# Cost-weighted placement of input-projection pieces among the attention steps, with convolution and dt step numbers derived from that placement

A Trainium2 kernel in raw Bass, reviewed for correctness before it was run.

## The reference

~~~python
import jax, jax.numpy as jnp
from jax import lax
import numpy as np
D_MODEL = 1024
BATCH = 1
SEQ = 1024
DEPTH = 1
CHUNK = 64
Q_BLOCK = 128
PLE_DIM = 256
DEEPNORM_ALPHA = (2 * DEPTH) ** 0.25
DEEPNORM_BETA = (8 * DEPTH) ** -0.25
LN_EPS = 1e-5
RMS_EPS = 1e-6
MIX_WIDTH = D_MODEL
HEAD_DIM = 64
POOL_WIDTH = MIX_WIDTH // 4
POOL_GROUPS = 4
POOL_GROUP_DIM = POOL_WIDTH // POOL_GROUPS
POOL_WINDOWS = (2, 4, 8, 16)
SSD_WIDTH = 3 * MIX_WIDTH // 8
SSD_HEADS = SSD_WIDTH // HEAD_DIM
SSD_GROUPS = 2
SSD_STATE = 128
SSD_CONV = 4
SSD_XBC_WIDTH = SSD_WIDTH + 2 * SSD_GROUPS * SSD_STATE
SB_WIDTH = MIX_WIDTH - POOL_WIDTH - SSD_WIDTH
SB_HEADS = SB_WIDTH // HEAD_DIM
COL_POOL = 0
COL_Z = COL_POOL + POOL_WIDTH
COL_XBC = COL_Z + SSD_WIDTH
COL_DT = COL_XBC + SSD_XBC_WIDTH
COL_Q = COL_DT + SSD_HEADS
COL_K = COL_Q + SB_WIDTH
COL_V = COL_K + SB_WIDTH
IN_COLS = COL_V + SB_WIDTH
D_FF = ((8 * D_MODEL // 3 + 255) // 256) * 256
FFN_CONV = 3
kernel_name = 'hybrid_pool_ssd_stickbreak_deepnorm_trunk'
def layer_norm(x, g, b):
    xf = x.astype(jnp.float32)
    mu = jnp.mean(xf, axis=-1, keepdims=True)
    var = jnp.mean(jnp.square(xf - mu), axis=-1, keepdims=True)
    y = (xf - mu) * lax.rsqrt(var + LN_EPS)
    return (y * g + b).astype(x.dtype)
def causal_depthwise_conv(x, w, b):
    k = w.shape[0]
    s_ = x.shape[1]
    xp = jnp.pad(x, ((0, 0), (k - 1, 0), (0, 0)))
    out = b
    for j in range(k):
        out = out + xp[:, j:j + s_] * w[j]
    return out
def multiscale_pool(u, w_pool, scale):
    b_, s_, _ = u.shape
    ug = u.reshape(b_, s_, POOL_GROUPS, POOL_GROUP_DIM).astype(jnp.float32)
    cs = jnp.concatenate([jnp.zeros_like(ug[:, :1]), jnp.cumsum(ug, axis=1)], axis=1)
    t = jnp.arange(s_)[:, None]
    win = jnp.array(POOL_WINDOWS, dtype=jnp.int32)[None, :]
    lo = jnp.maximum(t + 1 - win, 0)
    lower = cs[:, lo, jnp.arange(POOL_GROUPS)[None, :]]
    count = (t + 1 - lo).astype(jnp.float32)
    pooled = (cs[:, 1:] - lower) / count[..., None] - ug
    mixed = jnp.einsum('bsgc,gcd->bsgd', pooled.astype(u.dtype), w_pool)
    return mixed.reshape(b_, s_, POOL_WIDTH) * scale
def ssd_chunked_scan(xs, dt, a, bm, cm):
    b_, s_, h_, p_ = xs.shape
    c_ = s_ // CHUNK
    r_ = h_ // SSD_GROUPS
    xdt = (xs.astype(jnp.float32) * dt[..., None]).reshape(b_, c_, CHUNK, SSD_GROUPS, r_, p_)
    adt = (dt * a).reshape(b_, c_, CHUNK, SSD_GROUPS, r_)
    a_cum = jnp.cumsum(jnp.moveaxis(adt, 2, -1), axis=-1)
    bc = bm.astype(jnp.float32).reshape(b_, c_, CHUNK, SSD_GROUPS, SSD_STATE)
    cc = cm.astype(jnp.float32).reshape(b_, c_, CHUNK, SSD_GROUPS, SSD_STATE)
    causal = jnp.tril(jnp.ones((CHUNK, CHUNK), dtype=bool))
    seg = a_cum[..., :, None] - a_cum[..., None, :]
    decay = jnp.where(causal, jnp.exp(jnp.where(causal, seg, 0.0)), 0.0)
    cb = jnp.einsum('bclgn,bcsgn->bcgls', cc, bc)
    y_diag = jnp.einsum('bcgrls,bcsgrp->bclgrp', cb[:, :, :, None] * decay, xdt)
    decay_to_end = jnp.exp(a_cum[..., -1:] - a_cum)
    states = jnp.einsum('bclgn,bcgrl,bclgrp->bcgrpn', bc, decay_to_end, xdt)
    chunk_decay = jnp.exp(a_cum[..., -1])
    def carry_state(h, inp):
        st, dec = inp
        return h * dec[..., None, None] + st, h
    h0 = jnp.zeros_like(states[:, 0])
    _, h_prev = lax.scan(carry_state, h0, (jnp.moveaxis(states, 1, 0), jnp.moveaxis(chunk_decay, 1, 0)))
    h_prev = jnp.moveaxis(h_prev, 0, 1)
    y_off = jnp.einsum('bclgn,bcgrpn,bcgrl->bclgrp', cc, h_prev, jnp.exp(a_cum))
    return (y_diag + y_off).reshape(b_, s_, h_, p_)
def ssd_mixer(z, xbc, dt_raw, conv_w, conv_b, dt_bias, a_log, d_skip, norm_w):
    b_, s_, _ = xbc.shape
    xbc = jax.nn.silu(causal_depthwise_conv(xbc, conv_w, conv_b))
    xs = xbc[..., :SSD_WIDTH].reshape(b_, s_, SSD_HEADS, HEAD_DIM)
    bm = xbc[..., SSD_WIDTH:SSD_WIDTH + SSD_GROUPS * SSD_STATE].reshape(b_, s_, SSD_GROUPS, SSD_STATE)
    cm = xbc[..., SSD_WIDTH + SSD_GROUPS * SSD_STATE:].reshape(b_, s_, SSD_GROUPS, SSD_STATE)
    dt = jax.nn.softplus((dt_raw + dt_bias).astype(jnp.float32))
    a = -jnp.exp(a_log.astype(jnp.float32))
    y = ssd_chunked_scan(xs, dt, a, bm, cm) + xs.astype(jnp.float32) * d_skip[:, None]
    hg = (y.reshape(b_, s_, SSD_WIDTH) * jax.nn.silu(z.astype(jnp.float32)))
    hg = hg.reshape(b_, s_, SSD_GROUPS, SSD_WIDTH // SSD_GROUPS)
    hg = hg * lax.rsqrt(jnp.mean(jnp.square(hg), axis=-1, keepdims=True) + RMS_EPS)
    return (hg.reshape(b_, s_, SSD_WIDTH) * norm_w).astype(xbc.dtype)
def stick_breaking_attention(q, k, v):
    b_, s_, h_, d_ = q.shape
    scale = d_ ** -0.5
    outs = []
    for start in range(0, s_, Q_BLOCK):
        end = start + Q_BLOCK
        z = jnp.einsum('bqhd,bkhd->bhqk', q[:, start:end], k[:, :end]).astype(jnp.float32) * scale
        t_idx = start + jnp.arange(Q_BLOCK)[:, None]
        s_idx = jnp.arange(end)[None, :]
        strict = s_idx < t_idx
        log_not = jnp.where(strict, jax.nn.log_sigmoid(-z), 0.0)
        tail = lax.cumsum(log_not, axis=3, reverse=True) - log_not
        weights = jnp.where(strict, jnp.exp(jax.nn.log_sigmoid(z) + tail), 0.0)
        outs.append(jnp.einsum('bhqk,bkhd->bqhd', weights.astype(v.dtype), v[:, :end]))
    return jnp.concatenate(outs, axis=1)
def conv_glu_ffn(x, w_up, conv_w, conv_b, w_down):
    up = causal_depthwise_conv(x @ w_up, conv_w, conv_b)
    gate, val = up[..., :D_FF], up[..., D_FF:]
    return (jax.nn.silu(gate) * val) @ w_down
def setup_inputs(seed: int = 0) -> dict:
    key = jax.random.key(seed)
    ks = jax.random.split(key, 26)
    def nrm(k, shape, scale):
        return jax.random.normal(k, shape, jnp.float32) * scale
    dt0 = jnp.exp(jax.random.uniform(ks[6], (DEPTH, SSD_HEADS), jnp.float32, np.log(1e-3), np.log(1e-1)))
    return {
        'x': nrm(ks[0], (BATCH, SEQ, D_MODEL), 1.0),
        'p': nrm(ks[1], (DEPTH, BATCH, SEQ, PLE_DIM), 1.0),
        'w_in': nrm(ks[2], (DEPTH, D_MODEL, IN_COLS), D_MODEL ** -0.5),
        'pool_w': nrm(ks[3], (DEPTH, POOL_GROUPS, POOL_GROUP_DIM, POOL_GROUP_DIM), POOL_GROUP_DIM ** -0.5),
        'pool_scale': 1.0 + nrm(ks[4], (DEPTH, POOL_WIDTH), 0.1),
        'ssd_conv_w': nrm(ks[5], (DEPTH, SSD_CONV, SSD_XBC_WIDTH), SSD_CONV ** -0.5),
        'ssd_conv_b': nrm(ks[7], (DEPTH, SSD_XBC_WIDTH), 0.01),
        'ssd_dt_bias': dt0 + jnp.log(-jnp.expm1(-dt0)),
        'ssd_a_log': jnp.log(jax.random.uniform(ks[8], (DEPTH, SSD_HEADS), jnp.float32, 1.0, 16.0)),
        'ssd_d': 1.0 + nrm(ks[9], (DEPTH, SSD_HEADS), 0.1),
        'ssd_norm_w': 1.0 + nrm(ks[10], (DEPTH, SSD_WIDTH), 0.05),
        'w_out': nrm(ks[11], (DEPTH, MIX_WIDTH, D_MODEL), MIX_WIDTH ** -0.5 * DEEPNORM_BETA),
        'ln1_g': 1.0 + nrm(ks[12], (DEPTH, D_MODEL), 0.05),
        'ln1_b': nrm(ks[13], (DEPTH, D_MODEL), 0.01),
        'ffn_w_up': nrm(ks[14], (DEPTH, D_MODEL, 2 * D_FF), D_MODEL ** -0.5),
        'ffn_conv_w': nrm(ks[15], (DEPTH, FFN_CONV, 2 * D_FF), FFN_CONV ** -0.5),
        'ffn_conv_b': nrm(ks[16], (DEPTH, 2 * D_FF), 0.01),
        'ffn_w_down': nrm(ks[17], (DEPTH, D_FF, D_MODEL), D_FF ** -0.5 * DEEPNORM_BETA),
        'ln2_g': 1.0 + nrm(ks[18], (DEPTH, D_MODEL), 0.05),
        'ln2_b': nrm(ks[19], (DEPTH, D_MODEL), 0.01),
        'ple_w_gate': nrm(ks[20], (DEPTH, D_MODEL, D_MODEL), D_MODEL ** -0.5),
        'ple_w_proj': nrm(ks[21], (DEPTH, PLE_DIM, D_MODEL), PLE_DIM ** -0.5 * DEEPNORM_BETA),
    }
def reference(x, p, w_in, pool_w, pool_scale, ssd_conv_w, ssd_conv_b, ssd_dt_bias, ssd_a_log, ssd_d,
              ssd_norm_w, w_out, ln1_g, ln1_b, ffn_w_up, ffn_conv_w, ffn_conv_b, ffn_w_down, ln2_g, ln2_b,
              ple_w_gate, ple_w_proj):
    b_, s_, _ = x.shape
    for i in range(DEPTH):
        h = x @ w_in[i]
        pool_out = multiscale_pool(h[..., COL_POOL:COL_Z], pool_w[i], pool_scale[i])
        ssd_out = ssd_mixer(h[..., COL_Z:COL_XBC], h[..., COL_XBC:COL_DT], h[..., COL_DT:COL_Q],
                            ssd_conv_w[i], ssd_conv_b[i], ssd_dt_bias[i], ssd_a_log[i], ssd_d[i], ssd_norm_w[i])
        q = h[..., COL_Q:COL_K].reshape(b_, s_, SB_HEADS, HEAD_DIM)
        k = h[..., COL_K:COL_V].reshape(b_, s_, SB_HEADS, HEAD_DIM)
        v = h[..., COL_V:IN_COLS].reshape(b_, s_, SB_HEADS, HEAD_DIM)
        sb_out = stick_breaking_attention(q, k, v).reshape(b_, s_, SB_WIDTH)
        mix = jnp.concatenate([pool_out.astype(x.dtype), ssd_out.astype(x.dtype), sb_out.astype(x.dtype)], axis=-1) @ w_out[i]
        x = layer_norm(DEEPNORM_ALPHA * x + mix, ln1_g[i], ln1_b[i])
        ffn = conv_glu_ffn(x, ffn_w_up[i], ffn_conv_w[i], ffn_conv_b[i], ffn_w_down[i])
        ple = jax.nn.sigmoid(x @ ple_w_gate[i]) * (p[i] @ ple_w_proj[i])
        x = layer_norm(DEEPNORM_ALPHA * x + ffn + ple, ln2_g[i], ln2_b[i])
    return x
_drawn_inputs = setup_inputs
def setup_inputs(seed=0):
    import zlib
    import numpy as np
    out = dict(_drawn_inputs(seed))
    spreads = {}
    factors = {'pool_scale': 2.836,
     'ssd_conv_b': 8.0,
     'ssd_d': 2.94,
     'ssd_norm_w': 3.986,
     'ln1_b': 5.434,
     'ffn_conv_b': 8.0,
     'ln2_b': 5.693}
    for name, (base, spread) in spreads.items():
        noise = np.random.default_rng([zlib.crc32(name.encode()), seed]).standard_normal(out[name].shape)
        drawn = base * np.exp(spread * noise) if base else spread * noise
        out[name] = __import__('jax').numpy.asarray(drawn.astype(out[name].dtype))
    for name, factor in factors.items():
        out[name] = (out[name] * factor).astype(out[name].dtype)
    return out
~~~

## The kernel before

This version passed the check below.

Parts that the change does not touch are left out, as marked.

~~~python
from contextlib import ExitStack
import numpy as np
import concourse.bass as bass
from concourse import mybir
F32 = mybir.dt.float32
F32R = mybir.dt.float32r
I32 = mybir.dt.int32
SIGN = -2 ** 31
ALU = mybir.AluOpType
ACT = mybir.ActivationFunctionType
P = 128
D = 1024
S = 1024
HALF = 512
KT = D // P
MT = S // P
HEAD = 64
POOL_W = 256
SSD_W = 384
SSD_HEADS = 6
STATE = 128
CONV = 4
FF = 2816
FF_TILES = FF // P
PER_CHUNK = 2
CHUNKS = FF_TILES // PER_CHUNK
FF_CONV = 3
PLE_TILES = 2
ALPHA = 2.0 ** 0.25
LN_EPS = 1e-5
RMS_EPS = 1e-6
SCALE = HEAD ** -0.5
PAIRS = 3
BIG = 3.0e38
NEG = -3.0e4
COL_Z = POOL_W
COL_XBC = COL_Z + SSD_W
COL_DT = COL_XBC + SSD_W + 4 * STATE
COL_Q = COL_DT + SSD_HEADS
COL_K = COL_Q + 384
COL_V = COL_K + 384
H_TILES = ["x0", "x1", "x2", "B0", "B1", "C0", "C1", "z0", "z1", "z2", "p0", "p1"]
WINDOWS = [["v1", "q1", "k1", "x0", "x1", "x2"], ["v2", "q2", "k2", "B0", "B1", "C0"],
           ["dt", "C1", "z0", "z1", "z2", "p0", "p1"]]
IN_TILES = ["v0", "q0", "k0"] + [t for w in WINDOWS for t in w]
IN_COLS = {"q": COL_Q, "k": COL_K, "v": COL_V, "x": COL_XBC, "B": COL_XBC + SSD_W,
           "C": COL_XBC + SSD_W + 2 * STATE, "z": COL_Z, "p": 0}
TURNED = ["v0", "v1", "v2", "dt"]
UNITS = [("in", 0), ("in", 1)] + [("x", i) for i in range(KT)] + [("in", i) for i in range(2, len(IN_TILES))]
OUT_ORDER = [5, 6, 7, 0, 1, 3, 2, 4]
UNITS += [("out", i) for i in OUT_ORDER] + [("gate", 0), ("gate", 1)] + [("p", i) for i in range(PLE_TILES)]
UNITS += [("proj", i) for i in range(PLE_TILES)] + [("gate", i) for i in range(2, KT)]
FFN0 = len(UNITS)
UNITS += [("up", i) for i in range(4)]
for _c in range(1, CHUNKS - 1):
    UNITS += [("up", 4 * _c), ("down", 2 * _c - 2), ("down", 2 * _c - 1)] + [("up", 4 * _c + i) for i in (1, 2, 3)]
UNITS += [("up", 4 * (CHUNKS - 1) + i) for i in range(4)] + [("down", i) for i in range(FF_TILES - 4, FF_TILES)]
UNIT = {u: n for n, u in enumerate(UNITS)}
RAWS = 2
RINGS = 3
RING_OF = {}
for _n, _u in enumerate(UNITS):
    if _u[0] in ("in", "gate", "up", "down") and _n < len(UNITS) - 2:
        RING_OF[_n] = len(RING_OF)
FFN_R0 = RING_OF[FFN0]
TABLES = ["ident", "ones", "tri_le", "mask_lt", "cap_lt", "cap_le", "neg_ge", "neg_lt",
          "pool_cnt", "rms_0", "rms_1", "rms_2", "from_first", "from_last"]
STEPS = [(g, qh, kb, hd) for g in range(PAIRS) for qh in range(2)
         for kb in range(4 * qh + 3, -1, -1) for hd in range(2)]
NSTEP = len(STEPS)
PER_PAIR = NSTEP // PAIRS
def first_col(n):
    _, qh, kb, _ = STEPS[n]
    return max(0, P * kb - HALF * qh)
def on_diagonal(n):
    _, qh, kb, _ = STEPS[n]
    return kb >= 4 * qh
def ple_item(kind, j):
    return (2 * j if j > 1 else j) + (0 if kind == "gate" else 1 if j > 1 else 2)
def raw_place(n):
    return n if n < UNIT[("x", 0)] else n - KT
def projection_plan():
    p = 0
    pro = []
    for name in ("v0", "q0", "k0"):
        for h in range(2):
            pro.append(("tile", name, h, p))
            p += 1
    for h in range(2):
        pro.append(("turn", 0, h, p))
        p += 1
    by_step = []
    for g, window in enumerate(WINDOWS):
        pieces = []
        for i, name in enumerate(window):
            for h in range(2):
                it = ("tile", name, h, p)
                p += 1
                pieces += [(it, 0, 2), (it, 1, 2)]
            if name == "z2":
                pieces.append((("sums", "sums", 0, p), 0, 1))
                p += 1
            if (name[0] == "q" and i == 1) or (name == "C1" and g == 2):
                for hh in range(2):
                    pieces.append((("turn", g + 1, hh, p), 0, 1))
                    p += 1
        for s in range(PER_PAIR):
            a, b = s * len(pieces) // PER_PAIR, (s + 1) * len(pieces) // PER_PAIR
            by_step.append(pieces[a:b])
    return pro, by_step
PROLOGUE, BY_STEP = projection_plan()
PLACE = {}
for _it in PROLOGUE + [x[0] for s in BY_STEP for x in s]:
    PLACE[(_it[1], _it[2]) if _it[0] != "turn" else ("turn%d" % _it[1], _it[2])] = _it[3]
DONE_AT = [[it for it, part, parts in s if part == parts - 1] for s in BY_STEP]
STARTS = {}
for _s, _ps in enumerate(BY_STEP):
    for _it, _part, _parts in _ps:
        if _it[0] == "tile" and _it[2] == 0 and _part == 0:
            STARTS[IN_TILES.index(_it[1])] = _s
SPLIT_AT = {}
for _r in range(5, len(IN_TILES)):
    SPLIT_AT.setdefault(STARTS[_r - 2] + 1, []).append(_r)
CONV_AT = [25, 30, 38, 42, 46, 50, 56]
TAPS_AT = [(26, 27, 28), (31, 33, 34), (39, 40, 41), (43, 44, 45), (47, 48, 50), (51, 53, 54), (58, 59, 61)]
DT_AT = 57
SUMS_AT = 2 + next(s for s, d in enumerate(DONE_AT) if any(it[0] == "sums" for it in d))
GAIN_ON_VECTOR = (3, 5, 6, 7)
LAST_UP = 2 * KT + 4 * CHUNKS - 1
BY_RING = {r: n for n, r in RING_OF.items()}
QK_ORDER = [(it[1], it[2]) for it in PROLOGUE + [i for d in DONE_AT for i in d]
            if it[0] == "tile" and it[1][0] in "qk"]
TASKS = ["xt0", "xt1", "bt0", "bt1", "xt2", "xt3", "st0", "st1", "st2", "st3", "cb0", "cb1", "cu0", "cu1",
         "cu2", "cu3", "yy0", "cu4", "cu5", "yy1", "po0", "po1", "yy2", "rm0", "sp0", "sp2"]
TAIL = TASKS.index("rm0")
def task_place(name):
    pairs = [t % 4 if t < TAIL else 2 + (t - TAIL) % 2 for t in range(len(TASKS))]
    t = TASKS.index(name)
    return pairs[t], pairs[:t].count(pairs[t])
DTN = MT * SSD_HEADS
PARAM_SIZES = {"conv_w": 28, "conv_b": 7, "pool_scale": 2, "pool_inv": 2, "ssd_d": 3, "norm_w": 3, "dt_bias": DTN,
               "a_log": DTN, "ln1_g": KT, "ln1_b": KT, "ff_w": 3 * 2 * FF_TILES, "ff_b": 2 * FF_TILES}
PARAMS, N_PARAMS = {}, 0
for _k, _n in PARAM_SIZES.items():
    PARAMS[_k] = N_PARAMS
    N_PARAMS += _n
def build(nc, ctx, a, out):
    kb = 1024
    top = [2 * kb]
    def put(name, shape, dt=F32, at=None):
        size = -(-4 * int(np.prod(shape[1:])) // 32) * 32
        if at is None:
            at = top[0]
            top[0] += size
        assert at + size <= 229368, (name, at, size)
        return nc.alloc_sbuf_tensor_at(name, shape, dt, offset=at)
    def sem(name):
        return ctx.enter_context(nc.semaphore(name))
    raw = put("raw", [P, RAWS, D])
    wh = put("w_hi", [P, RINGS, D], F32R)
    wl = put("w_lo", [P, RINGS, D], F32R)
    tab = put("tables", [P, len(TABLES), P])
    neg_ge = put("neg_ge_r", [P, P], F32R)
    neg_lt = put("neg_lt_r", [P, P], F32R)
    pool_w = put("pool_w", [P, 2, P])
    par = put("params", [P, N_PARAMS])
    sm = put("small", [P, 10, DTN])
    st = put("ln_stats", [P, MT, 16])
    x0 = top[0]
    xh = put("x_hi", [P, KT, S], F32R)
    xl = put("x_lo", [P, KT, S], F32R)
    mh = put("mix_hi", [P, KT, S], F32R, x0)
    ml = put("mix_lo", [P, KT, S], F32R, x0 + 32 * kb)
    xdt = put("x_dt", [P, MT, SSD_W], F32, x0 + 2 * 4 * kb)
    xw = put("x_weighted", [P, MT, SSD_W], F32, x0 + (32 + 2 * 4) * kb)
    pa = put("pool_a", [P, S], F32, x0 + 32 * kb)
    pb = put("pool_b", [P, S], F32, x0 + 36 * kb)
    slot0 = top[0]
    def over(name, shape, first, dt=F32, of=0):
        assert first + (4 * int(np.prod(shape[1:])) + of * kb) / (4 * kb) <= 28, name
        return put(name, shape, dt, slot0 + (4 * first + of) * kb)
    stage = over("x_stage", [P, KT, S], 0)
    ht = over("h_tiles", [P, len(H_TILES), S], 1)
    sets = [13, 7]
    qh = [over("q_hi%d" % i, [P, S], sets[i], F32R) for i in range(2)]
    ql = [over("q_lo%d" % i, [P, S], sets[i] + 1, F32R) for i in range(2)]
    kh = [over("k_hi%d" % i, [P, S], sets[i] + 2, F32R) for i in range(2)]
    kl = [over("k_lo%d" % i, [P, S], sets[i] + 3, F32R) for i in range(2)]
    vn = [over("v_nat%d" % i, [P, MT, P], sets[i] + 4) for i in range(2)]
    vt = over("v_t", [P, S], 12)
    zs = over("z_scaled", [P, 3, HALF], 18)
    sph = over("sp_hi", [P, 3, HALF], 18, F32R, 6)
    spl = over("sp_lo", [P, 3, HALF], 18, F32R, 12)
    na = over("abs_z", [P, 2, HALF], 18, F32, 18)
    u = over("weights", [P, 2, HALF], 18, F32, 22)
    sp = over("softplus", [P, HALF], 18, F32, 26)
    sb = over("sb_out", [P, PAIRS, S], 25)
    cv = over("conv", [P, 7, S], 0)
    bn = over("b_natural", [P, 2, MT, P], 13)
    hs = over("states", [P, MT, SSD_W], 15)
    cb = over("cb", [P, 2, S], 18)
    wt = [over("decayed%d" % i, [P, 2, S], (20, 25)[i]) for i in range(2)]
    ce = [over("c_scaled%d" % i, [P, 2, S], (22, 13)[i]) for i in range(2)]
    tmp = over("tmp", [P, S], 24)
    out_slots = {5: (25, 26), 6: (27, 13), 7: (14, 11), 0: (12, 15), 1: (16, 17), 2: (18, 19), 3: (20, 21),
                 4: (22, 23)}
    oh = [over("wo_hi%d" % k, [P, D], out_slots[k][0], F32R) for k in range(KT)]
    ol = [over("wo_lo%d" % k, [P, D], out_slots[k][1], F32R) for k in range(KT)]
    acc = over("acc", [P, KT, S], 0)
    yn = over("y_nat", [P, 2, D], 8)
    xn = over("x_nat", [P, D], 10)
    ph = over("p_hi", [P, PLE_TILES, S], 11, F32R)
    pl = over("p_lo", [P, PLE_TILES, S], 13, F32R)
    pwh = over("proj_hi", [P, PLE_TILES, D], 15, F32R)
    pwl = over("proj_lo", [P, PLE_TILES, D], 17, F32R)
    sig = over("sigmoid", [P, 2, S], 19)
    hh = over("h_hi", [P, PER_CHUNK, S], 11, F32R)
    hl = over("h_lo", [P, PER_CHUNK, S], 13, F32R)
    cf = over("conv_ff", [P, 2, S], 21)
    hf = over("h_ff", [P, S], 24)
    lng = over("ln2_gain", [P, D], 8)
    lnb = over("ln2_bias", [P, D], 9)
    on = over("o_norm", [P, 4, D], 24)
    h2h = over("last_h_hi", [P, PER_CHUNK, S], 15, F32R)
    h2l = over("last_h_lo", [P, PER_CHUNK, S], 17, F32R)
    last_w = [[over("last_w%d%d" % (i, j), [P, D], s_, F32R) for j, s_ in enumerate(at)]
              for i, at in enumerate(((10, 23), (19, 20)))]
    ps = ctx.enter_context(nc.psum_tensor("ps", [P, 8, HALF], F32))
    def two(i):
        return ps[:, 2 * i:2 * i + 2, :].rearrange("p b n -> p (b n)")
    def table(name):
        return tab[:, TABLES.index(name), :]
    def param(name, i=0, n=1):
        c = PARAMS[name] + i
        return par[:, c:c + n]
    const_in = sem("const_in")
    const_r = sem("const_r")
    x_raw = [sem("x_raw%d" % i) for i in range(KT)]
    raw_in = [sem("raw_in%d" % i) for i in range(RAWS)]
    hi_done = sem("hi_done")
    split_done = sem("split_done")
    barrier = sem("barrier")
    p_full = sem("p_full")
    p_free = [sem("p_free%d" % i) for i in range(2)]
    qk_hi = sem("qk_hi")
    z_full, zs_done = sem("z_full"), sem("zs_done")
    e_done, l_done, lo_done = sem("e_done"), sem("l_done"), sem("lo_done")
    tri_full, u_done, w_done, av_done = sem("tri_full"), sem("u_done"), sem("w_done"), sem("av_done")
    o_out = sem("o_out")
    dve_chain = sem("dve_chain")
    pool_chain = sem("pool_chain")
    dt_v = sem("dt_v")
    dt_a = sem("dt_a")
    tap_done, conv_done, silu_done = sem("tap_done"), sem("conv_done"), sem("silu_done")
    d_full = sem("d_full")
    d_free = [sem("d_free%d" % i) for i in range(4)]
    decay_done = sem("decay_done")
    arg_done, wexp_done, wt_done = sem("arg_done"), sem("wexp_done"), sem("wt_done")
    xdt_done = sem("xdt_done")
    xw_done = sem("xw_done")
    hg_done, sq_done, nrm_done = sem("hg_done"), sem("sq_done"), sem("nrm_done")
    var_done, sqrt_done = sem("var_done"), sem("sqrt_done")
    rms_done = sem("rms_done")
    mixh = sem("mix_hi_done")
    ssd_split = sem("ssd_split")
    sb_split = sem("sb_split")
    pool_sum = sem("pool_sum")
    pool_scaled = sem("pool_scaled")
    pooled = sem("pooled")
    x_in, y_full, y_read, v_eps, v_sqrt = sem("x_in"), sem("y_full"), sem("y_read"), sem("v_eps"), sem("v_sqrt")
    y_norm, t_full, x1_done, x1_split = sem("y_norm"), sem("t_full"), sem("x1_done"), sem("x1_split")
    u_full, u_free, sig_done = sem("u_full"), sem("u_free"), sem("sig_done")
    tap_ff, tap_mid, silu_ff, prod_mid, h_done = (
        sem("tap_ff"), sem("tap_mid"), sem("silu_ff"), sem("prod_mid"), sem("h_done"))
    dn_full, dn_added = sem("dn_full"), sem("dn_added")
    half_full, half_tap, half_mid, half_conv, half_done = (
        sem("half_full"), sem("half_tap"), sem("half_mid"), sem("half_conv"), sem("half_done"))
    ln_in, o_full, o_eps, o_sqrt, o_aff, o_nrm, o_gain, o_bias = (
        sem("ln_in"), sem("o_full"), sem("o_eps"), sem("o_sqrt"), sem("o_aff"), sem("o_nrm"), sem("o_gain"),
        sem("o_bias"))
    o_last = sem("o_last")
    stored = [sem("stored%d" % i) for i in range(4)]
    def meet(eng, k):
        eng.drain().then_inc(barrier, 1)
        eng.wait_ge(barrier, 4 * k)
    def wait_evacuated(eng, p):
        eng.wait_ge(p_free[p % 2], p // 2 + 1)
    def bank_of(p):
        return ps[:, p if p < 4 else p % 2, :]
    def unit_place(n, lo):
        kind, i = UNITS[n]
        if kind == "x":
            return (xl if lo else xh)[:, i, :]
        if kind == "out":
            return (ol if lo else oh)[i][:, :]
        if kind == "p":
            return (pl if lo else ph)[:, i, :]
        if kind == "proj":
            return (pwl if lo else pwh)[:, i, :]
        if n not in RING_OF:
            return last_w[n - (len(UNITS) - 2)][int(lo)][:, :]
        return (wl if lo else wh)[:, RING_OF[n] % RINGS, :]
    def wait_ring_free(eng, n, it=0):
        if n not in RING_OF or RING_OF[n] < RINGS:
            return
        kind, i = UNITS[BY_RING[RING_OF[n] - RINGS]]
        if kind == "in":
            eng.wait_ge(p_full, PLACE[(IN_TILES[i], 1)] + 1)
        elif kind == "gate":
            eng.wait_ge(u_full, ple_item("gate", i) + 1)
        elif kind == "up":
            eng.wait_ge(u_full, 2 * KT + i + 1 + 4 * it)
        else:
            eng.wait_ge(dn_full, 16 * (i // 2 + 1) + 16 * it)
    def unit_raw(n):
        return stage[:, UNITS[n][1], :] if UNITS[n][0] == "x" else raw[:, n % RAWS, :]
    def hi(n, it=0):
        if UNITS[n][0] == "x":
            nc.scalar.wait_ge(x_raw[UNITS[n][1]], 16)
        else:
            nc.scalar.wait_ge(raw_in[n % RAWS], 16 * (raw_place(n) // RAWS + 1) + 16 * 6 // RAWS * it)
        wait_ring_free(nc.scalar, n, it)
        nc.scalar.activation(unit_place(n, False), unit_raw(n), ACT.Copy).then_inc(hi_done, 1)
    def lo(n, it=0, eng=nc.vector):
        eng.wait_ge(hi_done, n + 1 + 6 * it)
        eng.tensor_tensor(unit_place(n, True), unit_raw(n), unit_place(n, False).bitcast(F32),
# ... lines 327 to 333 left out
    def _(eng):
# ... lines 335 to 367 left out
        with eng.Fori(0, CHUNKS - 2) as it:
            for j in range(6):
# ... lines 370 to 373 left out
                eng.dma_start(raw[:, n % RAWS, :], src).then_inc(raw_in[n % RAWS], 16)
        for n in range(len(UNITS) - 8, len(UNITS)):
            load(n)
        for m in range(MT):
# ... lines 378 to 385 left out
    def _(eng):
# ... lines 387 to 391 left out
        def piece(it, part, parts):
            kind, name, h, p = it
            bank = bank_of(p)
            if part == 0 and p >= 4:
                wait_evacuated(eng, p - 2 if p >= 6 else p - 4)
            if kind == "tile":
                i = IN_TILES.index(name)
                n = UNIT[("in", i)]
                slot = RING_OF[n] % RINGS
                if part == 0 and h == 0:
                    eng.wait_ge(split_done, n + 1)
                for kt in range(part * KT // parts, (part + 1) * KT // parts):
                    c = slice(kt * P, (kt + 1) * P)
                    s_ = slice(h * HALF, (h + 1) * HALF)
                    if name == "dt":
                        mm(bank, wh[:, slot, c], xh[:, kt, s_], start=kt == 0, stop=False)
                        last = mm(bank, wh[:, slot, c], xl[:, kt, s_], start=False, stop=kt == KT - 1)
                    else:
                        last = three(bank, wh[:, slot, c], wl[:, slot, c], xh[:, kt, s_], xl[:, kt, s_],
                                     kt == 0, kt == KT - 1)
            elif kind == "turn":
                for hh_ in range(2):
                    wait_evacuated(eng, PLACE[(TURNED[name], hh_)])
# ... lines 415 to 423 left out
        def z_scores(n):
            g, q_half, key, hd = STEPS[n]
            if n % PER_PAIR == 0:
                for name in ("q%d" % g, "k%d" % g):
                    for h in range(2):
# ... lines 429 to 432 left out
            kc = slice(key * P, (key + 1) * P)
            c0 = first_col(n)
            qc = slice(q_half * HALF + c0, (q_half + 1) * HALF)
            s_ = g % 2
            three(ps[:, 2 + n % 2, c0:], kh[s_][r, kc], kl[s_][r, kc], qh[s_][r, qc], ql[s_][r, qc],
                  True, True).then_inc(z_full, 1)
        def suffix(n):
            hd, c0 = STEPS[n][3], first_col(n)
            first = STEPS[n][2] == 4 * STEPS[n][1] + 3
            eng.wait_ge(lo_done, n + 1)
# ... lines 443 to 446 left out
        def rest_and_values(n):
            g, q_half, key, hd = STEPS[n]
            c0 = first_col(n)
            eng.wait_ge(u_done, n + 1)
            if key:
# ... lines 452 to 455 left out
            o = 2 * g + q_half
            if first and o >= 2:
                eng.wait_ge(o_out, o - 1)
            if first and q_half == 0:
                for h in range(2):
                    wait_evacuated(eng, PLACE[("turn%d" % g, h)])
            eng.wait_ge(w_done, n + 1)
            r = slice(HEAD * hd, HEAD * hd + HEAD)
# ... lines 464 to 475 left out
        for it in PROLOGUE[4:]:
            if it[0] == "turn":
                eng.wait_ge(const_in, 48)
                eng.wait_ge(const_r, 1)
            piece(it, 0, 1)
        for n in range(-2, NSTEP):
            if n >= 0:
                suffix(n)
            if n + 2 < NSTEP:
                z_scores(n + 2)
            for pc in (BY_STEP[0] if n == -1 else BY_STEP[n] if n > 0 else []):
# ... lines 487 to 490 left out
        def bank_pair(name):
            pair, before = task_place(name)
            if before and name[:2] == "sp":
                eng.wait_ge(var_done, 1)
            elif before:
                eng.wait_ge(d_free[pair], before)
            return two(pair)
        def turn(dst, src):
            return nc.tensor.transpose(dst, src, table("ident"))
        def evacuated(name):
            pair, before = task_place(name)
            eng.wait_ge(d_free[pair], before + 1)
        def out_rows(m, kts):
            if kts[0] == OUT_ORDER[0] and m < 2:
                pairs = [task_place(name) for name in TASKS]
                eng.wait_ge(d_free[m], max(b + 1 for q, b in pairs if q == m))
                eng.wait_ge(sb_split, 3)
            t = slice(m * P, (m + 1) * P)
# ... lines 509 to 519 left out
        for name in TASKS:
# ... lines 521 to 551 left out
            elif kind == "bt":
                for c in range(MT):
                    last = turn(dst[:, c * P:(c + 1) * P], cv[:, 3 + i, c * P:(c + 1) * P])
            elif kind == "cb":
                for c in range(MT):
                    t = slice(c * P, (c + 1) * P)
                    last = mm(dst[:, t], cv[:, 3 + i, t], cv[:, 5 + i, t], start=True, stop=True)
            elif kind == "xt":
                for c in range(2):
                    for j in range(3):
                        last = turn(dst[:, c * HALF + j * P:c * HALF + (j + 1) * P],
                                    cv[:, j, (2 * i + c) * P:(2 * i + c + 1) * P])
            elif kind == "st":
# ... lines 565 to 602 left out
        def back(m):
# ... lines 604 to 607 left out
            for kt in range(KT):
                last = turn(dst[:, kt * P:(kt + 1) * P], yn[:, m % 2, kt * P:(kt + 1) * P])
            last.then_inc(t_full, 1)
        for m in range(2, MT):
# ... lines 612 to 615 left out
        def column_tile(item, slot, n, it=0, halves=(0, 1)):
            eng.wait_ge(split_done, n + 1 + 6 * it)
            for h in halves:
                s_ = slice(h * HALF, (h + 1) * HALF)
                for kt in range(KT):
                    c = slice(kt * P, (kt + 1) * P)
                    last = three(two(item % 2)[:, s_], wh[:, slot, c], wl[:, slot, c], mh[:, kt, s_], ml[:, kt, s_],
                                 kt == 0, kt == KT - 1)
                if h == 0 and item == LAST_UP:
                    last.then_inc(half_full, 1)
            if 1 in halves:
# ... lines 627 to 665 left out
        def turn_back(m):
# ... lines 667 to 674 left out
            for kt in range(KT):
                last = turn(two(m % 2)[:, kt * P:(kt + 1) * P], acc[:, kt, m * P:(m + 1) * P])
            last.then_inc(o_full, 1)
        def down(n, d, it=0):
# ... lines 679 to 725 left out
        with eng.Fori(0, CHUNKS - 3) as it:
            chunk(2, n1 + 6, it)
        n = len(UNITS) - 8
        for t in range(4):
            up(4 * (CHUNKS - 1) + t, n + t)
# ... lines 731 to 734 left out
    def _(eng):
        act = nc.scalar.activation
        def evacuate(it):
            kind, name, h, p = it
            if kind == "sums" or (kind == "turn" and name == 3):
                return
            eng.wait_ge(p_full, p + 1)
            bank = bank_of(p)
            s_ = slice(h * HALF, (h + 1) * HALF)
            if kind == "turn":
                act(vn[name % 2][:, 4 * h:4 * h + 4, :].rearrange("p m n -> p (m n)"), bank,
                    ACT.Copy).then_inc(p_free[p % 2], 1)
            elif name in H_TILES:
                if name == "p1":
                    for hh_ in range(2):
                        wait_evacuated(eng, PLACE[("turn3", hh_)])
                act(ht[:, H_TILES.index(name), s_], bank, ACT.Copy).then_inc(p_free[p % 2], 1)
            elif name in TURNED:
                g = TURNED.index(name)
                if g:
                    for hh_ in range(2):
                        wait_evacuated(eng, PLACE[("turn%d" % (g - 1), hh_)])
                act(vt[:, s_], bank, ACT.Copy).then_inc(p_free[p % 2], 1)
            else:
# ... lines 759 to 771 left out
        for it in PROLOGUE[4:]:
            evacuate(it)
        for n in range(-2, NSTEP + 1):
            if 0 <= n + 1 < NSTEP:
                k, c0 = n + 1, first_col(n + 1)
                eng.wait_ge(zs_done, k + 1)
                act(na[:, k % 2, c0:], na[:, k % 2, c0:], ACT.Exp, scale=-1.0).then_inc(e_done, 1)
                eng.wait_ge(e_done, k + 1)
                act(na[:, k % 2, c0:], na[:, k % 2, c0:], ACT.Ln, bias=1.0).then_inc(l_done, 1)
            if 0 <= n < NSTEP:
                c0 = first_col(n)
                eng.wait_ge(u_done, n + 1)
                act(u[:, n % 2, c0:], u[:, n % 2, c0:], ACT.Exp).then_inc(w_done, 1)
            if 0 <= n + 2 < NSTEP:
                k, c0 = n + 2, first_col(n + 2)
                eng.wait_ge(z_full, k + 1)
                if k >= 3:
                    eng.wait_ge(u_done, k - 2)
                act(zs[:, k % 3, c0:], ps[:, 2 + k % 2, c0:], ACT.Copy, scale=SCALE)
                act(na[:, k % 2, c0:], ps[:, 2 + k % 2, c0:], ACT.Abs, scale=SCALE).then_inc(zs_done, 1)
            for it in (DONE_AT[n - 1] if 1 <= n <= NSTEP else []):
                evacuate(it)
            for r in SPLIT_AT.get(n, []):
                hi(UNIT[("in", r)])
            if n in CONV_AT:
                j = CONV_AT.index(n)
                for hh_ in range(2):
                    wait_evacuated(eng, PLACE[(H_TILES[j], hh_)])
                if j:
                    eng.wait_ge(conv_done, j)
                act(cv[:, j, :], ht[:, j, :], ACT.Identity, scale=param("conv_w", 4 * j + 3),
                    bias=param("conv_b", j)).then_inc(tap_done, 1)
            if n == DT_AT + 1:
                eng.wait_ge(dt_v, 1)
                act(sm[:, 2, :], sm[:, 1, :], ACT.Exp).then_inc(dt_a, 1)
# ... lines 807 to 809 left out
            if n == SUMS_AT:
                eng.wait_ge(decay_done, 1)
                act(sm[:, 8, :], sm[:, 8, :], ACT.Exp).then_inc(dt_a, 1)
                act(sm[:, 9, :], sm[:, 7, :], ACT.Exp).then_inc(dt_a, 1)
            if n >= 1 and STEPS[n - 1][2] == 0 and STEPS[n - 1][3] == 1:
                g, q_half = STEPS[n - 1][:2]
                eng.wait_ge(av_done, n)
                act(sb[:, g, q_half * HALF:(q_half + 1) * HALF], ps[:, 6 + q_half, :],
                    ACT.Copy).then_inc(o_out, 1)
            if n == NSTEP - 1:
                eng.wait_ge(conv_done, 7)
                for j in range(3):
# ... lines 822 to 878 left out
        act(tmp[:, :], tmp[:, :], ACT.Sqrt).then_inc(sqrt_done, 1)
        for k, unit in enumerate(OUT_ORDER[5:]):
            hi(UNIT[("out", unit)])
            i = (1, 0, 2)[k]
# ... lines 883 to 912 left out
        def tap(c, t, it=0):
            item = 2 * KT + 4 * c + t
            eng.wait_ge(u_full, item + 1 + 4 * it)
            if c or t >= 2:
                eng.wait_ge(h_done, 2 * c + t // 2 + 2 * it)
            w, b = PARAMS["ff_w"] + 3 * (4 * c + t) + 2, PARAMS["ff_b"] + 4 * c + t
# ... lines 919 to 950 left out
        with eng.Fori(0, CHUNKS - 3) as it:
            chunk(2, n1 + 6, it)
        c, n = CHUNKS - 1, len(UNITS) - 8
        tap(c, 0)
        hi(n + 3)
# ... lines 956 to 978 left out
    def _(eng):
# ... lines 980 to 985 left out
        def evacuate(it):
            kind, name, h, p = it
            if kind == "sums":
                eng.wait_ge(p_full, p + 1)
                v.tensor_copy(sm[:, 6:8, :], ps[:, p % 2, 0:128].rearrange("p (k n) -> p k n", k=2)[:, :, 0:DTN]
                              ).then_inc(p_free[p % 2], 1)
                wait_evacuated(eng, p)
                v.tensor_tensor(sm[:, 8, :], sm[:, 7, :], sm[:, 6, :], ALU.subtract).then_inc(decay_done, 1)
            elif kind == "turn" and name == 3:
                eng.wait_ge(p_full, p + 1)
                f = slice(4 * h * SSD_HEADS, 4 * (h + 1) * SSD_HEADS)
# ... lines 997 to 1000 left out
                v.tensor_tensor(by_tile(sm[:, 0, f]), by_tile(sm[:, 0, f]), src[:, :, HEAD:HEAD + SSD_HEADS],
                                ALU.add).then_inc(p_free[p % 2], 1)
            elif kind == "tile" and name[0] in "qk":
                g, s_ = int(name[1]), slice(h * HALF, (h + 1) * HALF)
                eng.wait_ge(qk_hi, QK_ORDER.index((name, h)) + 1)
# ... lines 1006 to 1021 left out
        for it in PROLOGUE[4:]:
            evacuate(it)
        for n in range(-2, NSTEP + 1):
            if 0 <= n < NSTEP:
                c0, hd = first_col(n), STEPS[n][3]
                eng.wait_ge(tri_full, n + 1)
                if n >= 2:
# ... lines 1029 to 1034 left out
                ins.then_inc(u_done, 1)
            if 0 <= n + 1 < NSTEP:
                k, c0 = n + 1, first_col(n + 1)
                eng.wait_ge(l_done, k + 1)
                if k:
                    eng.wait_ge(lo_done, k)
                link(v.scalar_tensor_tensor(out=sp[:, c0:], in0=zs[:, k % 3, c0:], scalar=0.0,
                                            in1=na[:, k % 2, c0:], op0=ALU.max, op1=ALU.add))
                if on_diagonal(k):
                    d = sp[:, c0:c0 + P]
# ... lines 1045 to 1048 left out
                v.tensor_tensor(spl[:, k % 3, c0:], sp[:, c0:], sph[:, k % 3, c0:].bitcast(F32),
                                ALU.subtract).then_inc(lo_done, 1)
            for it in (DONE_AT[n - 1] if 1 <= n <= NSTEP else []):
                evacuate(it)
            for r in SPLIT_AT.get(n, []):
                if IN_TILES[r] == "dt":
                    split_dt(UNIT[("in", r)])
                else:
                    lo(UNIT[("in", r)])
            for j, at in enumerate(TAPS_AT):
                if n in at:
                    b = at.index(n) + 1
                    if b == 1:
                        eng.wait_ge(tap_done, j + 1)
                    ins = v.scalar_tensor_tensor(out=cv[:, j, b:], in0=ht[:, j, :S - b],
                                                 scalar=param("conv_w", 4 * j + 3 - b), in1=cv[:, j, b:],
                                                 op0=ALU.mult, op1=ALU.add)
                    if b < CONV - 1:
                        link(ins)
                    else:
                        ins.then_inc(conv_done, 1)
            if n == DT_AT:
                wait_evacuated(eng, PLACE[("turn3", 1)])
                v.tensor_scalar(sm[:, 1, :].bitcast(I32), sm[:, 0, :].bitcast(I32), SIGN, None,
                                ALU.bitwise_or).then_inc(dt_v, 1)
            if n == DT_AT + 2:
                eng.wait_ge(dt_a, 2)
                link(v.scalar_tensor_tensor(out=sm[:, 3, :], in0=sm[:, 0, :], scalar=0.0, in1=sm[:, 2, :],
                                            op0=ALU.max, op1=ALU.add))
                v.scalar_tensor_tensor(out=sm[:, 5, :], in0=sm[:, 3, :], scalar=-1.0, in1=sm[:, 4, :],
                                       op0=ALU.mult, op1=ALU.mult).then_inc(dt_v, 1)
# ... lines 1080 to 1121 left out
        for k in range(4):
            src, free = task("st%d" % k)
            for c in range(2 if k < 3 else 1):
# ... lines 1125 to 1128 left out
                ins = v.tensor_tensor(hs[:, ch + 1, :], hs[:, ch + 1, :], src[:, c * HALF:c * HALF + SSD_W], ALU.add)
                if c or k == 3:
                    ins.then_inc(free, 1)
                    evacuated("st%d" % k)
# ... lines 1133 to 1241 left out
        def product(c, i, it=0):
# ... lines 1243 to 1247 left out
            hi_, lo_ = (h2h, h2l) if last else (hh, hl)
            if c and not last:
                eng.wait_ge(dn_full, 16 * c + 16 * it)
            v.tensor_copy(hi_[:, i, :], hf[:, :]).then_inc(prod_mid, 1)
# ... lines 1252 to 1290 left out
        with eng.Fori(0, CHUNKS - 3) as it:
            chunk(2, n1 + 6, it)
        c, n = CHUNKS - 1, len(UNITS) - 8
        conv(c, 0)
        lo(n + 3)
# ... lines 1296 to 1302 left out
        def last_half(h):
# ... lines 1304 to 1306 left out
            for b, done in ((1, half_mid), (2, half_conv)):
                t = slice(max(h * HALF, b), (h + 1) * HALF)
                v.scalar_tensor_tensor(out=cf[:, 1, t], in0=src[:, t.start - b:t.stop - b],
                                       scalar=param("ff_w", w + 2 - b), in1=cf[:, 1, t],
# ... lines 1311 to 1335 left out
        gain(m)
        eng.wait_ge(o_gain, len(GAIN_ON_VECTOR))
        v.tensor_tensor(on[:, m % 4, :], on[:, m % 4, :], lnb[:, :], ALU.add).then_inc(o_last, 1)
    @block.gpsimd
# ... lines 1340 to 1397 left out
def _tables():
    i, j = np.arange(P)[:, None], np.arange(P)[None, :]
    one = lambda c: np.broadcast_to(c, (P, P)).astype(np.float32)
    cnt = np.ones((P, P), np.float32)
    for tile in range(2):
        for half in range(2):
            w = (2, 4, 8, 16)[2 * tile + half]
            cnt[HEAD * half:HEAD * half + HEAD, 16 * tile:16 * tile + 16] = w / np.minimum(np.arange(16) + 1, w)
    t = {"ident": one(i == j), "ones": one(i >= 0), "tri_le": one(i <= j), "mask_lt": one(i < j),
         "cap_lt": np.where(i < j, BIG, NEG), "cap_le": np.where(i <= j, BIG, NEG),
# ... lines 1408 to 1413 left out
def kernel(**inputs):
# ... lines 1415 to 1419 left out
    dt_cols = np.concatenate([dt_half, dt_half], axis=1)
    cols = np.concatenate([dt_cols if t == "dt" else
                           w_in[:, IN_COLS[t[0]] + P * int(t[1]):IN_COLS[t[0]] + P * int(t[1]) + P]
                           for t in IN_TILES], axis=1)
# ... lines 1424 to 1432 left out
    lanes = lambda v, n: np.broadcast_to(np.tile(v, n), (P, n * len(v)))
    cw = g["ssd_conv_w"][0].reshape(CONV, 7, P).transpose(2, 1, 0).reshape(P, 28)
    fw = g["ffn_conv_w"][0].reshape(FF_CONV, 2 * FF_TILES, P).transpose(2, 1, 0)[:, order].reshape(P, -1)
    fb = _columns(g["ffn_conv_b"][0])[:, order]
# ... lines 1437 to 1451 left out
    aps = {k: nc.dram_tensor(k, v.shape, mybir.dt.from_np(v.dtype), kind="ExternalInput").ap()
           for k, v in arrays.items()}
    out = nc.dram_tensor("out", (S, D), F32, kind="ExternalOutput").ap()
# ... lines 1455 to 1459 left out
~~~

## The change

The projection matmuls that run between the stick-breaking attention steps were dealt out by count, although diagonal steps are much shorter than full ones. The change gives each piece and each attention step a matmul cost and fills every step up to the mean load of its pair, so TensorE work is even along the window. The step numbers for the depthwise convolution, its taps and the dt softplus, previously written by hand, are now computed from when each tile is evacuated.

~~~diff
--- before.py
+++ after.py
@@ -103,11 +103,21 @@
             if (name[0] == "q" and i == 1) or (name == "C1" and g == 2):
                 for hh in range(2):
                     pieces.append((("turn", g + 1, hh, p), 0, 1))
                     p += 1
+        cost = [1 if it[0] == "sums" else 2 if it[0] == "turn" else 8 if it[1] == "dt" else 12
+                for it, _, _ in pieces]
+        steps = [11 * (HALF - first_col(g * PER_PAIR + s)) / HALF for s in range(PER_PAIR)]
+        per_step = (sum(cost) + sum(steps)) / PER_PAIR
+        used, i = 0.0, 0
         for s in range(PER_PAIR):
-            a, b = s * len(pieces) // PER_PAIR, (s + 1) * len(pieces) // PER_PAIR
-            by_step.append(pieces[a:b])
+            used += steps[s]
+            now = []
+            while i < len(pieces) and (used + cost[i] / 2 <= (s + 1) * per_step or s == PER_PAIR - 1):
+                now.append(pieces[i])
+                used += cost[i]
+                i += 1
+            by_step.append(now)
     return pro, by_step
 PROLOGUE, BY_STEP = projection_plan()
 PLACE = {}
 for _it in PROLOGUE + [x[0] for s in BY_STEP for x in s]:
@@ -120,11 +130,15 @@
             STARTS[IN_TILES.index(_it[1])] = _s
 SPLIT_AT = {}
 for _r in range(5, len(IN_TILES)):
     SPLIT_AT.setdefault(STARTS[_r - 2] + 1, []).append(_r)
-CONV_AT = [25, 30, 38, 42, 46, 50, 56]
-TAPS_AT = [(26, 27, 28), (31, 33, 34), (39, 40, 41), (43, 44, 45), (47, 48, 50), (51, 53, 54), (58, 59, 61)]
-DT_AT = 57
+def evacuated_at(*names):
+    return 1 + max(s for s, d in enumerate(DONE_AT) for it in d if it[:2] in names)
+CONV_AT, TAPS_AT = [], []
+for _name in H_TILES[:7]:
+    CONV_AT.append(max([evacuated_at(("tile", _name)) + 1] + [t[-1] + 1 for t in TAPS_AT[-1:]]))
+    TAPS_AT.append([s for s in range(CONV_AT[-1] + 1, NSTEP) if s not in SPLIT_AT][:CONV - 1])
+DT_AT = evacuated_at(("turn", 3)) + 1
 SUMS_AT = 2 + next(s for s, d in enumerate(DONE_AT) if any(it[0] == "sums" for it in d))
 GAIN_ON_VECTOR = (3, 5, 6, 7)
 LAST_UP = 2 * KT + 4 * CHUNKS - 1
 BY_RING = {r: n for n, r in RING_OF.items()}
~~~

## The check

The check is the build for the chip, then a run in the instruction-level simulator with its race detector on. The run must end, and the outputs must be finite and agree with the reference within bounds. The ways it can end:

A. it passes
B. a data race: two accesses to the same memory (SBUF, PSUM or DRAM) that nothing orders, a PSUM bank conflict among them
C. a semaphore race: a wait that different increments can meet, or an increment or clear that is not ordered with a wait and can change what the wait sees
D. deadlock or hang: instructions wait on each other for ever, whether the build finds the cycle, the simulator stops, or the run times out
E. NaN or inf turns up in an output or on the way
F. wrong values: finite, but they differ from the reference by more than the check allows
G. a read of memory that was never written or still holds another tile's data, or an access out of bounds
H. the build refuses the kernel: no space, an operand or instruction that the hardware rules do not allow, or a check of the builder such as low-precision accumulation
I. the chip stops the program with an error

## The review, before the run

**PSUM banks of the projection items (highest risk).** Items with `p >= 4` alternate between two banks. Before its first part, an item executes `wait_evacuated(eng, p - 2 if p >= 6 else p - 4)`.

ScalarE and VectorE evacuate an item one iteration after TensorE finishes it: `for it in (DONE_AT[n - 1] if 1 <= n <= NSTEP else [])`. In that iteration, ahead of the evacuation, ScalarE waits `u_done, n + 1` and `z_full, k + 1` with k = n + 2. Those need `suffix(n)` and `z_scores(n + 2)`, which TensorE issues at the top of its own iteration n.

So item p may start in step s only if item p-2 finished in a step strictly before s. The old count-based split kept this. The new packing does not state it anywhere.

**Packing, windows 0 and 1.** The pieces cost 292 and the steps 198, so `per_step` is 20.417. Steps 6 and 7 get [second part of q h1, turn h0] and [turn h1, first part of k h0]. Turn h1 starts in step 7 and q h1 finished in step 6, so it is safe. The remaining starts also keep the distance.

**Packing, window 2.** The pieces cost 32 + 288 + 4 + 1 = 325, the steps 198, and `per_step` is 523/24 = 21.792.
- s0: two dt pieces, used 18.75.
- s1: from 21.5, two dt pieces to 37.5. C1 passes with 43.5 <= 43.583, used 49.5.
- s2: one C1 piece, used 67.
- s3: one C1 piece, used 84.5. The next would need 90.5 <= 87.17.
- s4: 92.75 with the step's cost, limit 108.958. The last C1 piece takes it to 104.75. Turn h0 (105.75) fits, used 106.75. Turn h1 (107.75) fits, used 108.75.

Global step 52 therefore holds the end of C1 h1, turn3 h0 and turn3 h1.

The places are 8 prologue items, 14 per window for two windows, then dt 36–37, C1 38–39 and turn3 40–41. Item 41 waits for item 39, which is `p_free[1] >= 20`, and item 39 was finished in that same step.

ScalarE copies item 39 out at n = 53. Before that it needs `u_done >= 54`, so VectorE needs `tri_full >= 54`, so TensorE needs `suffix(53)`. TensorE is still in iteration 52, waiting inside `piece`. The Trainium skill's architecture page says engines run separate instruction streams and meet only through semaphores, so nothing can release this cycle. In the old split, turn3 h0 was in local step 6 and turn3 h1 in step 7, which kept it legal.

**Other starts in window 2.** dt h1 and C1 h0 start at 49 (needed items finished at 47 and 48). C1 h1 starts at 51 (49), turn3 h0 at 52 (50), z0 h0 at 53 (52). The sums item is at 63 (60), and p0 h0 is at 63 (62). Only item 41 breaks the rule.

**Weight rings.** `SPLIT_AT` comes to 1, 4, 8, 11, 15, 20, 25, 28, 32, 35, 39, 44, 49, 50, 54, 57, 60. Among the tightest, z1 at 50 reuses dt's slot, and dt h1 finishes at 49. Each split precedes the start of its tile. Safe.

**Convolution.** `CONV_AT` becomes 15, 20, 25, 39, 44, 49, 54, with taps such as (16,17,18) and (55,56,58). `cv` tile j lies over `ht` tile j-1, and `eng.wait_ge(conv_done, j)` orders that. `wait_evacuated` covers its input. Slot 0 held only tile 0 of `x_stage`, which is consumed before any projection. Safe.

**dt and sums.** `DT_AT` is 54, the last dt step is 56, and sums runs at 63. The order holds.

**Set reuse.** C1 lands on `q_hi1` in iterations 51 and later, after pair 1's last scores (issued in iteration 45). `vt` keeps its explicit turn waits. Safe.

**Numerics, shapes, space.** The same matmuls run in the same item order. No new operand or allocation appears.

**Least trusted place:** `while i < len(pieces) and (used + cost[i] / 2 <= (s + 1) * per_step ...)`, which puts no limit on short items sharing a step with the item two places earlier.

Chances: A 3%, B 2%, C 1%, D 91%, E 0.5%, F 1%, G 1%, H 0.5%, I 0%.
Forecast: D.

## The result

The version deadlocked.

~~~text
DeadlockException: Deadlock detected!
simulate(): machine quiescent with 9 timeline(s) still parked — deadlock:
  core 0 I-188: parked on SemWait { wait: SyncWait { sync_type: semaphore, id: 113, ant_name: Some("split_done"), wait_mode: sem_ge_imm, wait_value: Some(28), wait_reg: None }, receive_overhead_ns: 0 }
  core 0 I-1924: parked on SemWait { wait: SyncWait { sync_type: semaphore, id: 117, ant_name: Some("p_free1"), wait_mode: sem_ge_imm, wait_value: Some(20), wait_reg: None }, receive_overhead_ns: 12 }
  core 0 I-5896: parked on SemWait { wait: SyncWait { sync_type: semaphore, id: 125, ant_name: Some("u_done"), wait_mode: sem_ge_imm, wait_value: Some(54), wait_reg: None }, receive_overhead_ns: 8 }
  core 0 I-5898: parked on DeviceAcquire { device: Engine { engine: Activation, component: WAIT_STAGE }, role: OTHER, parts: DeviceParts { mask: 65535, mode: 0 } }
  core 0 I-7467: parked on SemWait { wait: SyncWait { sync_type: semaphore, id: 124, ant_name: Some("tri_full"), wait_mode: sem_ge_imm, wait_value: Some(54), wait_reg: None }, receive_overhead_ns: 11 }
  core 0 I-8653: parked on SemWait { wait: SyncWait { sync_type: semaphore, id: 114, ant_name: Some("barrier"), wait_mode: sem_ge_imm, wait_value: Some(4), wait_reg: None }, receive_overhead_ns: 35 }
  core 0 I-8655: parked on DeviceAcquire { device: Engine { engine: Pool, component: WAIT_STAGE }, role: OTHER, parts: DeviceParts { mask: 65535, mode: 0 } }
  core 0 I-8784: parked on DeviceAcquire { device: Engine { engine: Pool, component: WAIT_STAGE }, role: OTHER, parts: DeviceParts { mask: 65535, mode: 0 } }
  Core 0: ACT waits for DVE, DVE waits for PE, PE waits for ACT.
  The program has branches, so an instruction said to be still to come may never run.
  Core 0: ACT is stuck at I-5896 (Activation, kernel.py:798): u_done (Sem125) is 53 and must be >= 54. DVE I-7470 (TensorTensor, kernel.py:1048) would add 1, but comes 2 instructions after I-7467, where DVE is stuck; 18 more instructions would add to it.
  Core 0: DVE is stuck at I-7467 (EventSemaphore, just before kernel.py:1044): tri_full (Sem124) is 53 and must be >= 54. PE I-1936 (Matmult, kernel.py:459) would add 1, but comes 9 instructions after I-1924, where PE is stuck; 18 more instructions would add to it.
  Core 0: PE is stuck at I-1924 (EventSemaphore, just before kernel.py:430): p_free1 (Sem117) is 19 and must be >= 20. ACT I-5902 (Activation, kernel.py:765) would add 1, but comes 4 instructions after I-5896, where ACT is stuck; 6 more instructions would add to it.
[cut]
~~~

## The repair

A later version passed the same check. Against the failing version:

~~~diff
--- before.py
+++ after.py
@@ -107,22 +107,25 @@
         cost = [1 if it[0] == "sums" else 2 if it[0] == "turn" else 8 if it[1] == "dt" else 12
                 for it, _, _ in pieces]
         steps = [11 * (HALF - first_col(g * PER_PAIR + s)) / HALF for s in range(PER_PAIR)]
         per_step = (sum(cost) + sum(steps)) / PER_PAIR
         used, i = 0.0, 0
         for s in range(PER_PAIR):
             used += steps[s]
             now = []
             while i < len(pieces) and (used + cost[i] / 2 <= (s + 1) * per_step or s == PER_PAIR - 1):
+                if any(part == parts - 1 and it[3] == pieces[i][0][3] - 2 for it, part, parts in now):
+                    break
                 now.append(pieces[i])
                 used += cost[i]
                 i += 1
             by_step.append(now)
+        assert i == len(pieces)
     return pro, by_step
 PROLOGUE, BY_STEP = projection_plan()
 PLACE = {}
 for _it in PROLOGUE + [x[0] for s in BY_STEP for x in s]:
     PLACE[(_it[1], _it[2]) if _it[0] != "turn" else ("turn%d" % _it[1], _it[2])] = _it[3]
 DONE_AT = [[it for it, part, parts in s if part == parts - 1] for s in BY_STEP]
 STARTS = {}
 for _s, _ps in enumerate(BY_STEP):
     for _it, _part, _parts in _ps:
~~~

## Which parts matter

Each of these was run through the same check:

- only the part of the repair at lines 116 to 116 (from `now.append(pieces[i])`) of the failing version: passed the check
- only the part of the repair at lines 120 to 120 (from `return pro, by_step`) of the failing version: deadlocked, as before

## Why

**The constraint.** Projection items with place `p >= 4` alternate between two PSUM banks. Before its first part, TensorE runs `wait_evacuated(eng, p - 2 if p >= 6 else p - 4)`. ScalarE and VectorE evacuate an item one iteration after the step in which it ends: `for it in (DONE_AT[n - 1] if 1 <= n <= NSTEP else [])`. In that iteration both first wait on work that TensorE issues at the top of its own iteration of that number, one step after the item ended. So item p may not start in the step in which item p-2 ends.

**The lines at fault.** The new `while i < len(pieces) and (used + cost[i] / 2 <= (s + 1) * per_step ...)` limits a step by cost alone. A turn counts 2, so short items slip in behind a long one.

**The arithmetic, third window.** Pieces sum to 325 and steps to 198, so `per_step` is 523/24 = 21.792. Local step 4 begins at 92.75, against a limit of 108.958. The last part of C1 h1 (place 39) brings `used` to 104.75, turn3 h0 (place 40) to 106.75, and turn3 h1 (place 41) still fits, since 107.75 <= 108.958. Global step 52 thus holds both the end of item 39 and the start of item 41. The first two windows escape narrowly: in local step 6 their second turn needs 143 against 142.917.

**The cycle.**
- TensorE, in step 52, has issued `suffix(52)` and `z_scores(54)`. It stands at item 41's wait, 39 // 2 + 1 = 20: "p_free1 (Sem117) is 19 and must be >= 20". `suffix(53)`, which raises `tri_full` to 54, comes later in its code.
- ScalarE, at n = 53, stands at `eng.wait_ge(u_done, n + 1)`: "u_done (Sem125) is 53 and must be >= 54". Its copy of item 39, which raises `p_free1`, comes later in that iteration.
- VectorE, at n = 53, stands at `eng.wait_ge(tri_full, n + 1)`: "tri_full (Sem124) is 53 and must be >= 54". Its `u_done` increment comes after that.

So TensorE waits for ScalarE, ScalarE for VectorE, VectorE for TensorE. The report says after the ScalarE instruction that would release `p_free1`, "6 more instructions would add to it"; the odd places after 39 are 41, 43, 45, 47, 49 and 51, which is six.

The parked `split_done` wait for 28 fits a follower: 28 requires the split of z2, which comes at n = 54. The Pool and barrier entries are off the cycle that the tool names.

**The repair.** The `if any(...)` with `break` stops filling a step when a piece already in `now` finishes the item two places earlier. Turn3 h1 moves to step 53. There `suffix(53)` and `z_scores(55)` precede it, so VectorE and ScalarE pass their waits and item 39 is evacuated. This removes the cycle; no wait was weakened. By the same arithmetic `used` reaches 129 at the end of local step 5 in both versions, so later pieces keep their steps. `DT_AT` moves from 54 to 55.

That part alone passed. `assert i == len(pieces)` alone deadlocked as before. In the failing version the last step takes every remaining piece, so it cannot fire. With the `break` it guards against pieces being dropped.

The derived `CONV_AT`, `TAPS_AT` and `DT_AT` are not part of the cycle and stay in the passing version.

**Not settled.** The runs do not show whether the new placement is faster. The guard does not cover a turn placed in the step in which its own source tile ends, which the turn also waits for; the current tables do not do that, and it was not run.

## On a chip

It would hang on a chip as well: the three engines stand at semaphore waits, and every increment that could release one lies behind another of them in its own instruction stream. This rests on the code, and on the Trainium skill's page on debugging hangs, which lists unsatisfiable semaphore waits as a cause of kernel hangs and says that an execute which outlives the timeout ends as `NRT_TIMEOUT` or status 1204; no chip run is shown.

## The review in hindsight

The review was right in letter, place and semaphore values. The deciding step came early: it turned the bank wait and the one-iteration delay of evacuation into a rule, "item p may start in step s only if item p-2 finished in a step strictly before s". It then ran the new packing by hand, tested its starts against the rule and found one item that broke it.

It named global step 52, item 41 behind item 39, `p_free[1] >= 20`, `u_done >= 54` and `tri_full >= 54`. The report shows the same three waits and values. Comparing with the old split, which put the two turns in local steps 6 and 7, showed that the change removed a spacing that had held without being written down.

It was terse in one place. For the first two windows it said "so it is safe" without the margin: the second turn misses local step 6 by 143 against 142.917, so those windows escape by chance and not by any rule in the code.

## What to carry to other kernels

When static work is re-dealt among the steps of a software pipeline, write down the spacing that buffer reuse needs, and test every item of the new table against it; a balance of cost need not preserve it. With two banks and an evacuation one step late that first waits on work the producer issues in that later step, an item must not start in the step in which the item two places earlier ends. Look first at cheap items, since a cost limit lets several of them into one step behind a long one.
